# A change to a kernel

A Trainium2 kernel in raw Bass. Each change is traced through the code before it is run; then its result is given, and at the end why.

## The inputs

From the reference program:

~~~python
D_MODEL = 1024
BATCH = 1
SEQ = 512
DEPTH = 1
POOL_WINDOWS = (2, 4, 8, 16)
POOL_GROUPS = len(POOL_WINDOWS)
POOL_GROUP_DIM = D_MODEL // 16
POOL_WIDTH = POOL_GROUPS * POOL_GROUP_DIM
ATTN_PATTERNS = ((128, 1), (512, 4), (2048, 16))
N_ATTN_GROUPS = len(ATTN_PATTERNS)
HEAD_DIM = 64
HEADS_PER_GROUP = 4
N_ATTN_HEADS = N_ATTN_GROUPS * HEADS_PER_GROUP
ATTN_WIDTH = N_ATTN_HEADS * HEAD_DIM
ATTN_OUT_WIDTH = HEADS_PER_GROUP * HEAD_DIM
ROPE_THETA = 10000.0
BLOCK = 128
N_BRANCHES = 2
IN_WIDTH = POOL_WIDTH + 3 * ATTN_WIDTH + N_BRANCHES * D_MODEL
D_FF = ((8 * D_MODEL // 3 + 255) // 256) * 256
N_MOD = 9
EPS = 1e-6
DEPTH_2 = 2
N_MIXERS = 2
N_CONV_LAYERS = (DEPTH_2 + N_MIXERS - 1) // N_MIXERS
N_ATTN_LAYERS = DEPTH_2 // N_MIXERS
CONV_WIDTH = 3
N_HEADS = 16
KV_LATENT = 128
N_IDX_HEADS = 8
IDX_DIM = 64
TOPK_MAX = 256
Q_BLOCK = 128
ATTN_IN_WIDTH = N_HEADS * KV_LATENT + KV_LATENT + N_IDX_HEADS * IDX_DIM + IDX_DIM + N_IDX_HEADS
N_BUCKETS = 32
def setup_inputs(seed=0):
    out = dict(first_inputs(seed))
    for name, value in second_inputs(seed + 1).items():
        if name != "x":
            out[name + "_2"] = value
    return out
def setup_inputs(seed=0):
    import zlib
    import numpy as np
    out = dict(_drawn_inputs(seed))
    spreads = {}
    factors = {'g_norm_ffn1': 4.297,
     'g_norm_mix': 4.205,
     'pool_scale': 2.729,
     'g_norm_ffn2': 4.483,
     'kv_norm_g_2': 8.0,
     'kidx_ln_g_2': 8.0,
     'kidx_ln_b_2': 8.0,
     'router_bg_2': 6.78,
     'router_be_2': 8.0}
    for name, (base, spread) in spreads.items():
        noise = np.random.default_rng([zlib.crc32(name.encode()), seed]).standard_normal(out[name].shape)
        drawn = base * np.exp(spread * noise) if base else spread * noise
        out[name] = __import__('jax').numpy.asarray(drawn.astype(out[name].dtype))
    for name, factor in factors.items():
        out[name] = (out[name] * factor).astype(out[name].dtype)
    return out
~~~

## The kernel

This version passes the check below. Parts that the changes do not touch are left out, as marked.

~~~python
from contextlib import ExitStack
import numpy as np
import concourse.bass as bass
from concourse import mybir
F32 = mybir.dt.float32
I32 = mybir.dt.int32
U32 = mybir.dt.uint32
F32R = mybir.dt.float32r
ALU = mybir.AluOpType
ACT = mybir.ActivationFunctionType
AXX = mybir.AxisListType.X
P = 128
SEQ = 512
D = 1024
KT = D // P
# ... lines 16 to 30 left out
LATENT = 128
# ... lines 32 to 46 left out
ADA_FIRST = 8
# ... lines 48 to 60 left out
CC = {}
# ... lines 62 to 68 left out
def constants():
# ... lines 70 to 87 left out
    for tile in range(2):
        for half in range(2):
            w = 2 ** (1 + 2 * tile + half)
            at = CC["recip"] + tile * SEQ
            c[64 * half:64 * half + 64, at:at + SEQ] = (np.float32(1) / np.minimum(t + 1, w).astype(np.float32))[None]
# ... lines 93 to 102 left out
        self.eng, self.sem, self.n = eng, sem, 0
# ... lines 104 to 108 left out
def build(nc, A, out):
    with ExitStack() as ctx:
# ... lines 111 to 113 left out
        def sem(name):
            if name not in _sems:
                _sems[name] = ctx.enter_context(nc.semaphore(name))
            return _sems[name]
        H = sb("H", [P, KT, SEQ])
        HT = H[:].rearrange("p k s -> p (k s)").rearrange("p (t d) -> p t d", t=TT)
# ... lines 120 to 129 left out
        gates = sb("gates", [P, 24])
# ... lines 131 to 152 left out
        bank = [ctx.enter_context(nc.psum_tensor(f"bank{i}", [P, 512], F32)) for i in range(8)]
        ident = keep[:, CC["ident"]:CC["ident"] + P]
        causal = keep[:, CC["causal"]:CC["causal"] + P]
        before = keep[:, CC["before"]:CC["before"] + P]
# ... lines 157 to 161 left out
        def area(at, *shape):
            n = int(np.prod(shape))
            assert at + n <= 28544, (at, shape)
            v = arena[:, at:at + n]
# ... lines 166 to 170 left out
        def rounded(at, a, b):
            assert at + a * b <= 28544
            return parts[:, at:at + a * b].rearrange("p (a b) -> p a b", a=a)
# ... lines 174 to 186 left out
        STAGE = [SEL[:, h:h + 2].rearrange("p t d -> p (t d)").rearrange("p (k s) -> p k s", k=4) for h in (0, 2)]
        EARLY = (rounded(8192, 4, SEQ), rounded(10240, 4, SEQ))
# ... lines 189 to 269 left out
        VB = area(25600, 640)
        BKT = area(26240, 640)
        RB = area(26880, 16)
        W8 = area(26896, TT, 8)
        DS = area(26928, 512)
        ROW2 = area(27440, D)
        def query_bank(h):
            return bank[2 + h] if h < 2 else bank[4 + h % 4]
        def probs(u):
            qb, h = u // HEADS2, u % HEADS2
            return PT4[:, u // 4 % 2, 0:qb + 1, P * (h % 4):P * (h % 4) + P]
        RESID_BANKS = ((6, 7), (2, 3), (1, 4), (6, 7))
        def given_at(i):
            return [g for g in range(16) if 4 * g + 7 + g // 4 == i]
        def out_slot(name, q):
            return 4 * ((q + (name == "dsa_out")) % 2)
        def turned_banks(j, t):
            return tail_banks(t) if j == 1 else (bank[t], bank[4 + t])
        def out_first(name):
            return 4 if name in ("ffn0_out", "mix_out", "ffn1_out") else 0
        HALF_SUMS = (bank[4][:, 256:258], bank[7][:, 256:258])
# ... lines 291 to 303 stand in the diff
            at = (6, 0, 2, 4)[t]
            return bank[at], bank[at + 1]
        def ln_col(j, which, k):
            return col(("ln1_", "ln2_")[j % 2] + which, 8 * (j // 2) + k)
        def tall(w, c0, n):
            return w[:, c0:c0 + n].rearrange("(k p) n -> p k n", p=P)
        def flat(w, k0, nk, c0, n):
            return w[k0 * P:(k0 + nk) * P, c0:c0 + n].rearrange("(k p) n -> p k n", p=P)
        stream_a, stream_b = [], []
        def ffn_at(i, c):
            if i:
                return first["ffn1"] + 2 * c + (LATE_HERE if c else 0)
            return first["ffn0"] + (0 if c == 0 else 6 if c == 1 else 3 + 4 * c)
        def ada_of(c):
            a = ADA_FIRST + (0 if c == 0 else 1 + 2 * (c - 1))
            return list(range(a, a + {0: 1, 10: 3}.get(c, 2)))
        first = {}
        def outs(stream, name, w, kts):
            first[name] = len(stream)
            n = 0
            for half in range(2):
                for k0 in range(0, kts, 4):
                    n += 1
                    if name == "ffn0_out" and n == 3:
                        ada_chunks(2)
                    nk = min(4, kts - k0)
                    stream.append((flat(w, k0, nk, 512 * half, 512), nk, 512, name + "_used", n))
# ... lines 331 to 370 left out
        for j in range(4):
            for which, at in enumerate((1024, 2048, 0)):
                stream_a.append((tall(A["conv_w_in"], at + 256 * j, 256), KT, 256,
# ... lines 374 to 404 left out
        for which in "ab":
# ... lines 406 to 416 left out
        for name, which, ns in [
                ("ffn0", "a", [ffn_at(0, c) + w for c in range(FT // 2) for w in range(2)]),
                ("ffn0_out", "a", [first["ffn0_out"] + q + (2 if q > 1 else 0) for q in range(12)]),
                ("mix", "a", [mix_at[c] for c in (0, 1, 2, 3, 4, 5, 6, 8, 9)]),
                ("gates", "a", [mix_at[10 + g] for g in range(8)]),
                ("mix_out", "a", range(first["mix_out"], first["mix_out"] + 4)),
                ("ffn1", "a", [ffn_at(1, c) + w for c in range(FT // 2) for w in range(2)]),
                ("ffn1_out", "a", range(first["ffn1_out"], first["ffn1_out"] + 12)),
# ... lines 425 to 432 left out
        for name, m in (("ffn0", KT), ("ffn0_out", 2 * FT), ("mix", 2 * KT), ("mix_out", KT), ("ffn1", 2 * KT), ("ffn1_out", 2 * FT),
# ... lines 434 to 437 left out
        def high(i):
# ... lines 439 to 441 left out
            m, g = i - split_at["mix"], i - split_at["gates"]
# ... lines 443 to 459 left out
        def high_free(i):
            g = i - split_at["gates"]
# ... lines 462 to 470 left out
            if i == split_at["conv"] + 1:
                return ("t_low", tiles_at["ffn1_out"] + FT + 12)
# ... lines 473 to 484 left out
        def landed(eng, which, n, more=0):
            eng.wait_ge(sem(f"w_{slots[which][n]}"), 16 * count[which][n] + more)
        ATT = dict(mm=16, s=16, max=16, e=16, ri=16, p=16, tp=8, pt=8, pv=16, y=8)
        OUTS = ("ffn0_out", "mix_out", "ffn1_out", "conv_out", "dsa_out")
# ... lines 489 to 495 left out
        def _(sp):
            def load(which, n):
                src, nk, cols, _, _ = streams[which][n]
                slot = slots[which][n]
                if isinstance(src, list):
                    for piece, c0, c1 in src:
                        sp.dma_start(wview(slot, nk, cols)[:, :, c0:c1], piece).then_inc(sem(f"w_{slot}"), 16)
                    return
                sp.dma_start(wview(slot, nk, cols), src).then_inc(sem(f"w_{slot}"), 16)
# ... lines 505 to 525 left out
            for layer in range(2):
# ... lines 527 to 543 left out
                sp.wait_ge(sem(name + "_used"), 8 if layer else 4)
# ... lines 545 to 608 left out
            pool.wait_ge(sem("ffn0_out_used"), 12)
# ... lines 610 to 689 left out
        def _(act):
# ... lines 691 to 694 left out
            def evac(dst, src, s):
                A_(dst, src, ACT.Copy).then_inc(sem(s), 1)
# ... lines 697 to 702 left out
            def weights_high(i, j=None, more=0):
                which, n = splits[i]
                landed(act, which, n, more)
                if i >= WBUF and high_free(i):
                    s, v = high_free(i)
                    act.wait_ge(sem(s), v if j is None else j)
                buf, nk, cols = high(i)
                A_(buf, ring[:, slots[which][n], 0:nk * cols], ACT.Copy).then_inc(sem("w_high"), 1)
            def tile_high(dst, src):
                A_(dst, src, ACT.Copy).then_inc(sem("t_high"), 1)
            def out_high(name, kts, rhs, dst, ready, norm_no=None, staged=False):
                n = 2 * -(-kts // 4)
                for q in range(n):
# ... lines 716 to 719 left out
                    if (kts > KT or q < n // 2) and (q or not staged):
                        if kts > KT and q >= 2:
                            act.wait_ge(sem(name + "_used"), q - 1)
                        k0 = 4 * (q % (n // 2))
                        for k in range(k0, min(k0 + 4, kts)):
# ... lines 725 to 729 left out
                    if q == n // 2 + 1 and norm_no is not None:
                        squares(norm_no, range(4))
            def squares(i, tiles):
                for k in tiles:
                    act.wait_ge(sem("h"), H_AT[i] + k + 1)
                    A_(U[:, k], H[:, k], ACT.Square).then_inc(sem("squares"), 1)
# ... lines 736 to 942 left out
            def square(i, th, d):
                act.wait_ge(sem("h"), half_count(i, d, th))
                C = half_tokens(th)
                A_(U[:, 4 + d, C], H[:, 4 + d, C], ACT.Square).then_inc(sem("squares"), 1)
# ... lines 947 to 1004 left out
                act.wait_ge(sem("ffn0_out_used"), 12)
# ... lines 1006 to 1022 left out
            def halves_swapped(r, src):
                if r >= 2:
                    act.wait_ge(sem("rope"), r - 1)
                for at in range(0, P, 32):
                    A_(bank[4 + r % 2][at:at + 32, :], src[at ^ 32:(at ^ 32) + 32, :], ACT.Copy)
            for m in range(MIX):
                act.wait_ge(sem("mix_tile"), m + 1)
                src = bank[m % 4][:]
                if 6 <= m < 18:
                    halves_swapped(m - 6, bank[m % 4])
                if m < 4:
                    evac(V[:, 0, m], src[:, 0:256], "mix_evac")
                elif m < 6:
                    evac(PB[:, m - 4, 16:528], src, "mix_evac")
                elif m < 12:
                    act.wait_ge(sem("tables"), 2)
                    evac(Q[:, m - 6], src, "mix_evac")
                elif m < 18:
                    evac(K[:, m - 12], src, "mix_evac")
                else:
                    evac(V[:, 1:3, m - 18], src.rearrange("p (g n) -> p g n", g=2), "mix_evac")
                if m % 2 and 5 <= m < 18:
                    weights_high(split_at["mix"] + (m + 1) // 2)
            weights_high(split_at["gates"] + 1)
# ... lines 1047 to 1072 left out
            for p in range(1, 8):
# ... lines 1074 to 1077 left out
                if p < 7:
                    weights_high(split_at["gates"] + p + 1)
# ... lines 1080 to 1178 left out
        def _(dve):
            st = Steps(dve, sem("dve_step"))
            TSc, STT, TTn = nc.vector.tensor_scalar, nc.vector.scalar_tensor_tensor, nc.vector.tensor_tensor
# ... lines 1182 to 1186 left out
            def ada(n, a, r, more=0):
# ... lines 1188 to 1192 left out
                for k in range(KT):
# ... lines 1194 to 1196 left out
                    else:
                        if k % 2 == 0:
                            dve.wait_ge(sem("ada_step"), steps_before(a) + k)
                        i = STT(out=acc, in0=w[:, k], scalar=csil[:, k:k + 1], in1=acc, op0=ALU.mult, op1=ALU.add)
# ... lines 1201 to 1206 left out
                at = a * 8 - 8 * ADA_FIRST
                dst = ada_part[:, at:at + 8] if isinstance(a, int) else ada_part[:, bass.ds(at, 8)]
# ... lines 1209 to 1214 left out
            def modulated_gains(i):
                a = 24 * i
                g = PC[("g_ffn1", "g_mix", "g_ffn2")[i]]
                st.did(STT(out=gains[:, 8 * i:8 * i + 8], in0=mod[:, a + 8:a + 16], scalar=1.0,
                           in1=par[:, g:g + 8], op0=ALU.add, op1=ALU.mult))
            def modulated_gates(i):
                a = 24 * i
                st.did(TSc(gates[:, 8 * i:8 * i + 8], mod[:, a + 16:a + 24], (0.5, 1.0, 0.5)[i], None, ALU.mult))
            def weights_low(i, j=None):
                dve.wait_ge(sem("w_high"), (i if j is None else j) + 1)
                n = slots[splits[i][0]][splits[i][1]]
                buf, nk, cols = high(i)
                TTn(ring_low[:, n, 0:nk * cols], ring[:, n, 0:nk * cols], buf.bitcast(F32), ALU.subtract)\
                    .then_inc(sem("w_low"), 1)
            def tile_low(m, pair, at, src):
                dve.wait_ge(sem("t_high"), m + 1)
                TTn(pair[1][:, at], src, pair[0][:, at].bitcast(F32), ALU.subtract).then_inc(sem("t_low"), 1)
            def out_low(name, kts, rhs, pair, first_half, presum=None, idle={}, half_at=None, staged=False):
                n = 2 * -(-kts // 4)
                m = tiles_at[name]
# ... lines 1235 to 1241 stand in the diff
                        weights_low(split_at[name] + q)
                    if name != "mix_out" and (kts > KT or q < n // 2):
                        k0 = 4 * (q % (n // 2))
                        for k in range(k0, min(k0 + 4, kts)):
                            if q or not (staged or name == "dsa_out"):
                                tile_low(m, pair, out_slot(name, q) + k - k0, rhs(k))
                            m += 1
# ... lines 1249 to 1255 stand in the diff
                        TTn(U[:, 0], U[:, 0], U[:, 2], ALU.add).then_inc(sem("presum"), 1)
            def roots(i):
                dve.wait_ge(sem("root"), i + 1)
                seq(nc.vector.reciprocal(small[:, 52:56], small[:, 48:52]))
                for t in range(TT):
                    TSc(diag[:, t], ident, small[:, 52 + t:53 + t], None, ALU.mult).then_inc(sem("diag"), 1)
            def ffn(i):
                b, g, silu, base, s0 = sem("ffn_b"), sem("ffn_g"), sem("ffn_silu"), FT * i, split_at[f"ffn{i}"]
                def tile(j, r):
                    dve.wait_ge(silu, j + (base + 1))
                    dve.wait_ge(b, j + (base + 1))
                    dst = G[:, j] if isinstance(j, int) else G[:, bass.ds(j, 1)].rearrange("p a s -> p (a s)")
                    TTn(dst, bank[2 * (r % 2) + 1][:], dst, ALU.mult).then_inc(g, 1)
                def some_ada(c, it, which):
                    for m in which:
                        a = ada_of(c)[m]
                        now = a if it is None else it * 6 + a
                        ada(ada_at(c, m), now, a, 0 if it is None else it * 32)
                def late_ada(c):
                    for m in range(LATE_HERE):
                        a = ADA_FFN + (LATE_HERE if c else 0) + m
                        ada(ffn_at(1, c) + 2 + m, a, a)
                def out_ada(m):
                    ada(first["ffn0_out"] + 2 + m, ADA_FFN - 2 + m, ADA_FFN - 2 + m)
                def pair(c, it, s_next):
# ... lines 1281 to 1288 left out
                    for s in range(2):
                        if i == 0:
                            some_ada(c, it, range(1, n) if s else range(1))
                        if s_next[s] is not None:
                            weights_low(s_next[s], None if it is None else it * 6 + s_next[s])
                        j = 2 * c + s
                        tile(j if it is None else it * 6 + j, s)
# ... lines 1296 to 1303 left out
                with dve.Fori(0, 3) as it:
                    for r in range(3):
                        pair(1 + r, it, (s0 + 4 + 2 * r, s0 + 5 + 2 * r))
                pair(10, None, (s0 + 22, None))
                def modulation():
                    if i:
                        ada_mod(ADA_FFN, ADA_ALL)
                        dve.wait_ge(sem("ada_mod"), ADA_ALL)
                        modulated_gates(2)
                        st.wait()
                        return
                    ada_mod(ADA_FIRST, ADA_FFN)
                    dve.wait_ge(sem("ada_mod"), ADA_FFN)
                    modulated_gates(0)
                    modulated_gains(1)
                    modulated_gates(1)
                    modulated_gains(2)
                    st.wait()
                out_low(f"ffn{i}_out", FT, lambda k: G[:, k], UP,
                        lambda: gated_add(f"ffn{i}_out", 6, 16 * i, 0), 1 + 2 * i,
                        {4: modulation} if i else {2: lambda: out_ada(0), 3: lambda: out_ada(1), 4: angles, 5: modulation}, staged=True)
# ... lines 1325 to 1336 stand in the diff
                for t in range(2 * th, 2 * th + 2):
                    TSc(diag[:, t], ident, small[:, 52 + t:53 + t], None, ALU.mult).then_inc(sem("diag"), 1)
            def normed_half(i, th, n):
                k, C = TILES[i][n], half_tokens(th)
                if n == 0:
                    dve.wait_ge(sem("rstd"), 2 * i + th)
                gain = gains[:, 8 * i + k:8 * i + k + 1] if i < 3 else col("g_final", k)
                STT(out=U[:, k, C], in0=H[:, k, C], scalar=gain, in1=HALF_RSTD[th],
                    op0=ALU.mult, op1=ALU.mult).then_inc(sem("normed"), 1)
            def rest_half(i, th, n):
                k, C = TILES[i][n], half_tokens(th)
                dve.wait_ge(sem("t_high"), tiles_at[{2: "ffn1", 3: "conv"}[i]] + 8 * th + n + 1)
                part = UP[0][:, k, C].bitcast(F32)
                if i == 2:
                    x = STT(out=UP[1][:, k, C], in0=U[:, k, C], scalar=mod[:, 48 + k:49 + k], in1=part,
                            op0=ALU.add, op1=ALU.subtract)
                else:
                    x = TTn(UP[1][:, k, C], U[:, k, C], part, ALU.subtract)
                x.then_inc(sem("t_low"), 1)
            def norm_in_halves(i):
                for d in range(4):
# ... lines 1358 to 1415 left out
            def bank_ready(name, n, half, d):
                if half and d < 3:
                    dve.wait_ge(sem("out_bank"), OUT_BANK[name] + d + 1)
                else:
                    dve.wait_ge(sem(name + "_used"), n * (half + 1))
            def gated_add(name, n, gate, half):
                for d in range(4):
                    k = 4 * half + d
                    bank_ready(name, n, half, d)
                    STT(out=H[:, k], in0=bank[k ^ out_first(name)][:], scalar=gates[:, gate + k:gate + k + 1], in1=H[:, k],
                        op0=ALU.mult, op1=ALU.add).then_inc(sem("h"), 1)
            def deep_add(j, t, half, src):
                n = 4 * j + (4 + t if half else t) + 1
                h = HT[:, t, 512 * half:512 * half + 512]
                STT(out=h, in0=h, scalar=ALPHA, in1=src, op0=ALU.mult, op1=ALU.add).then_inc(sem("ht"), 1)
# ... lines 1431 to 1435 left out
            def normal(j, t):
                dve.wait_ge(sem("sd"), 4 * j + t + 1)
                seq(nc.vector.reciprocal(RS[:, t:t + 1], SD[:, t:t + 1]))
                if j == 1:
                    STT(out=NMR[:, t:t + 1], in0=MV[:, t, 0:1], scalar=-1.0, in1=RS[:, t:t + 1], op0=ALU.mult,
# ... lines 1441 to 1452 left out
            def stored(t):
# ... lines 1454 to 1458 left out
                for h in range(2):
                    C = slice(512 * h, 512 * h + 512)
                    st.did(STT(out=HT[:, t, C], in0=tail_banks(t)[h][:], scalar=mean, in1=ROWS[:, 2, C],
# ... lines 1462 to 1464 left out
                for C in (slice(0, D),) if t < 3 else (slice(0, 512), slice(512, D)):
                    STT(out=HT[:, t, C], in0=HT[:, t, C], scalar=RS[:, t:t + 1], in1=ROWS[:, 3, C], op0=ALU.mult, op1=ALU.add)\
# ... lines 1467 to 1500 left out
            def angles():
# ... lines 1502 to 1511 left out
                for c in (c1, c2, c3):
                    seq(STT(out=ang, in0=k1, scalar=-c, in1=ang, op0=ALU.mult, op1=ALU.add))
# ... lines 1514 to 1522 left out
            def vector(g):
# ... lines 1524 to 1528 left out
                if g % 2 == 0:
                    C = slice(2 * g, 2 * g + 4)
                    seq(STT(out=gains[:, C], in0=mod[:, c:c + 4], scalar=1.0, in1=par[:, PC["g_ffn1"] + 2 * g:PC["g_ffn1"] + 2 * g + 4],
                            op0=ALU.add, op1=ALU.mult))
            def first_low(i, part):
# ... lines 1534 to 1536 left out
                TTn(ring_low[:, n, C], ring[:, n, C], high(i)[0][:, C].bitcast(F32), ALU.subtract)\
                    .then_inc(sem(("opening", "w_low")[part]), 1)
            def normed(k):
                STT(out=U[:, k], in0=H[:, k], scalar=gains[:, k:k + 1], in1=bank[6][:],
                    op0=ALU.mult, op1=ALU.mult).then_inc(sem("normed"), 1)
            def rest_of(k):
                dve.wait_ge(sem("t_high"), tiles_at["ffn0"] + k + 1)
                STT(out=UP[1][:, k], in0=U[:, k], scalar=mod[:, k:k + 1], in1=UP[0][:, k].bitcast(F32),
# ... lines 1545 to 1548 left out
            for k in range(KT):
                dve.wait_ge(sem("x_tp"), k + 1)
                nc.vector.tensor_copy(H[:, k], bank[k % 4][:]).then_inc(sem("x_h"), 1)
                if k == 6:
                    dve.wait_ge(sem("keep"), 16)
                    roots(0)
            dve.wait_ge(sem("x_h"), KT)
            dve.wait_ge(sem("rstd"), 1)
            normed(0)
            vector(1)
            first_low(0, 0)
            rest_of(0)
            normed(1)
            rest_of(1)
            normed(2)
            first_low(1, 0)
            rest_of(2)
            normed(3)
            rest_of(3)
            first_low(0, 1)
            first_low(1, 1)
            vector(2)
            for k in range(4, KT):
                normed(k)
            vector(3)
# ... lines 1574 to 1579 stand in the diff
            weights_low(split_at["mix"] + 2)
            dve.wait_ge(sem("mix_const"), 48)
            for r in range(12):
                if r % 2 == 0:
                    weights_low(split_at["mix"] + 3 + r // 2)
                t = Q[:, r] if r < 6 else K[:, r - 6]
                dve.wait_ge(sem("mix_evac"), r + 7)
                st.did(TTn(RT[:, 0], t, cosT, ALU.mult))
                st.did(TTn(RT[:, 1], bank[4 + r % 2][:], sinT, ALU.mult))
                st.wait()
                TTn(t, RT[:, 0], RT[:, 1], ALU.add).then_inc(sem("rope"), 1)
                dve.wait_ge(sem("rope"), r + 1)
            weights_low(split_at["mix"] + 9)
            st.wait()
            dve.wait_ge(sem("pool_d"), 1)
            dve.wait_ge(sem("yp"), 2)
            def masked(p):
                c = p % CLASSES
                dve.wait_ge(sem("att_mm"), 2 * p + 2)
                if p >= 2:
                    dve.wait_ge(sem("att_tp"), p - 1)
                for s in range(2):
# ... lines 1602 to 1604 left out
                    st.did(STT(out=S[:, 0:512], in0=lo[:], scalar=HEAD ** -0.5, in1=band[:, c],
                               op0=ALU.mult, op1=ALU.add))
                    st.did(STT(out=S[:, 512:640], in0=hi[:, 0:P], scalar=HEAD ** -0.5, in1=causal,
                               op0=ALU.mult, op1=ALU.add))
                    STT(out=S[:, 640:768], in0=hi[:, P:2 * P], scalar=HEAD ** -0.5, in1=mod4,
# ... lines 1610 to 1625 left out
            weights_low(split_at["gates"] + 1)
            for p in range(8):
# ... lines 1628 to 1631 left out
                if 1 <= p < 7:
                    weights_low(split_at["gates"] + p + 1)
            mixed(7)
            dve.wait_ge(sem("att_y"), 8)
            dve.wait_ge(sem("mix_evac"), MIX + 16)
            dve.wait_ge(sem("mix_const"), 48)
            for d in range(KT):
                if d:
                    dve.wait_ge(sem("merged"), d)
                dve.wait_ge(sem("merge_ab"), d + 1)
                st.did(TTn(MG[:, d], bank[(2 * d) % 4][:], GT[:, d], ALU.mult))
                st.did(TTn(RT2[:], bank[(2 * d + 1) % 4][:], GT[:, 8 + d], ALU.mult))
                st.wait()
                TTn(MG[:, d], MG[:, d], RT2[:], ALU.add).then_inc(sem("merged"), 1)
                if d == 1:
                    weights_low(split_at["mix_out"])
                if d:
                    tile_low(tiles_at["mix_out"] + d - 1, UP_MIX, d - 1, MG[:, d - 1])
            tile_low(tiles_at["mix_out"] + KT - 1, UP_MIX, KT - 1, MG[:, KT - 1])
            out_low("mix_out", KT, lambda k: MG[:, k], UP_MIX, lambda: gated_add("mix_out", 2, 8, 0), 2)
            weights_low(split_at["ffn1"])
# ... lines 1653 to 1658 stand in the diff
            weights_low(split_at["conv"] + 2)
            st.did(nc.vector.memset(CU[:, :, 0:2], 0.0))
            st.wait()
            for d in range(KT):
                cu, cv = CU[:, d % 2], CV[:, d % 2]
                dve.wait_ge(sem("conv_cg"), d + 1)
                dve.wait_ge(sem("conv_h"), d + 1)
                TTn(cu[:, 2:SEQ + 2], conv_bank(d, 1)[:], CG[:, d % 2], ALU.mult).then_inc(sem("conv_u"), 1)
                dve.wait_ge(sem("conv_u"), d + 1)
                seq(TSc(cv, cu[:, 0:SEQ], col("conv_k", d), None, ALU.mult))
                seq(STT(out=cv, in0=cu[:, 1:SEQ + 1], scalar=col("conv_k", 8 + d), in1=cv, op0=ALU.mult, op1=ALU.add))
                seq(STT(out=cv, in0=cu[:, 2:SEQ + 2], scalar=col("conv_k", 16 + d), in1=cv, op0=ALU.mult, op1=ALU.add))
                if 2 <= d < 6:
                    tile_low(tiles_at["conv_out"] + d - 2, EARLY, d - 2, BC[:, d - 2])
                if d % 2:
                    for i in range(2 if d < 7 else 1):
                        weights_low(split_at["conv"] + 3 * (d // 2 + 1) + i)
                dve.wait_ge(sem("conv_b"), d + 1)
                TTn(BC[:, d], conv_bank(d, 2)[:], cv, ALU.mult).then_inc(sem("conv_bc"), 1)
                if d % 2 and d < 7:
                    weights_low(split_at["conv"] + 3 * (d // 2 + 1) + 2)
            def deep_out(name, n, j, half, tiles=range(TT)):
                for t in tiles:
# ... lines 1682 to 1687 left out
            def moe(l):
# ... lines 1689 to 1698 left out
                el, oh, tie, oh1, oh2, rest8 = [r[:, at:at + 32].rearrange("p (t e) -> p t e", t=TT)
                                                for at in (336, 368, 400, 432, 464, 496)]
                E0, E1, tmp = [r[:, at:at + 256].rearrange("p (t n) -> p t n", t=TT) for at in (528, 1792, 1536)]
# ... lines 1702 to 1727 left out
                seq(STT(out=rest8, in0=oh1, scalar=TAKEN, in1=el, op0=ALU.mult, op1=ALU.add))
# ... lines 1729 to 1744 left out
                def picked(i, now):
# ... lines 1746 to 1749 left out
                    for t in range(TT):
                        dve.wait_ge(made, i * 8 + (t + 1))
                        STT(out=OH[:, t], in0=lane, scalar=now[:, t:t + 1], in1=EQ[:, 1, t], op0=ALU.is_equal, op1=ALU.add)\
# ... lines 1753 to 1755 left out
                def pick_weights(i, now):
                    for t in range(TT):
                        TSc(EQ[:, 0, t], lane, now[:, t:t + 1], w0[:, t:t + 1], ALU.is_equal, ALU.mult).then_inc(made, 1)
                    for t in range(TT):
                        dve.wait_ge(made, i * 8 + (5 + t))
                        x = STT(out=WS[:, t], in0=EQ[:, 1, t], scalar=w1[:, t:t + 1], in1=EQ[:, 0, t], op0=ALU.mult, op1=ALU.add)
# ... lines 1762 to 1772 left out
                seq(STT(out=w0, in0=ex, scalar=1.0, in1=gden, op0=ALU.add, op1=ALU.mult))
# ... lines 1774 to 1804 left out
                STT(out=BASE[:, of_layer], in0=at_quad, scalar=float(QUAD), in1=before_it, op0=ALU.mult, op1=ALU.add)\
# ... lines 1806 to 1817 left out
                def rest(i):
                    for h in range(2):
                        dve.wait_ge(sem("turn_yh"), i * 2 + (h + 1))
                        STT(out=YL[:, h], in0=bank[4 + h][:], scalar=WL, in1=YH[:, h].bitcast(F32),
                            op0=ALU.mult, op1=ALU.subtract).then_inc(sem("turn_yl"), 1)
                def collect(i, start=False):
# ... lines 1824 to 1826 left out
                    for t in range(TT):
                        if start:
                            dve.wait_ge(sem("resid"), 8 * l + t + 1)
                        for h in range(2):
                            dve.wait_ge(sem("turn_f"), i * 8 + (2 * t + h + 1))
                            H_ = HT[:, t, 512 * h:512 * h + 512]
                            if start:
                                x = STT(out=H_, in0=H_, scalar=ALPHA, in1=bank[sum_bank(t, h)][:], op0=ALU.mult, op1=ALU.add)
# ... lines 1835 to 1878 left out
            for t in range(TT):
                at = 200 * (t % 2)
                st.did(nc.vector.tensor_copy(CKV[:, t], bank[6 + t // 2][:, at:at + LATENT]))
# ... lines 1882 to 1886 left out
            for t in range(TT):
                at = 200 * (t % 2) + LATENT
                st.did(nc.vector.tensor_copy(KI[:, t, 0:64], bank[6 + t // 2][:, at:at + 64]))
                st.did(TSc(W8[:, t], bank[6 + t // 2][:, at + 64:at + 72], IDX_HEADS ** -0.5, None, ALU.mult))
# ... lines 1891 to 1906 left out
            for t in range(TT):
                STT(out=CKV[:, t], in0=CKV[:, t], scalar=DS[:, 208 + t:209 + t], in1=kvg[:],
                    op0=ALU.mult, op1=ALU.mult).then_inc(sem("ckv"), 1)
            for t in range(TT):
                st.did(STT(out=KI[:, t, 0:64], in0=KI[:, t, 0:64], scalar=DS[:, 212 + t:213 + t], in1=lng[:],
# ... lines 1912 to 1920 left out
            for qb in range(1, TT):
                n = (qb + 1) * P
                acc = SM[:, qb - 1, 0:n]
                for h in range(IDX_HEADS):
# ... lines 1925 to 1928 left out
                    else:
                        STT(out=acc, in0=IR[:, m % 2, 0:n], scalar=w, in1=acc, op0=ALU.mult, op1=ALU.add)\
# ... lines 1931 to 1993 left out
        def _(pe):
# ... lines 1995 to 2003 left out
                landed(pe, "a", ada_first[a])
                if a >= 4:
                    pe.wait_ge(sem("ada_row"), a // 2 - 1)
                w = chunk("a", ada_first[a])
                for k in range(4):
                    x = mm(bank[4 + a // 2 % 2][32 * k:32 * k + 32, :], CZ[:, 4 * (a % 2) + k], w[:, k],
                           start=(a % 2 == 0), stop=(a % 2 == 1))
                x.then_inc(sem("ada_mm"), 1)
            def ada_sums(g):
                pe.wait_ge(sem("ada_row"), g + 1)
                if g:
                    pe.wait_ge(sem("ada_mod"), 2 * g)
                for q in range(4):
                    x = mm(bank[7][:, 4 * g + q:4 * g + q + 1], AROW[:, g % 2, P * q:P * q + P], ones[:, 0:1], start=True, stop=True)
                x.then_inc(sem("ada_sum"), 1)
            def rstd(i):
                for t in range(TT):
                    pe.wait_ge(sem("diag"), TT * i + t + 1)
                    x = mm(bank[6][:, P * t:P * t + P], ones[:], diag[:, t], start=True, stop=True)
                x.then_inc(sem("rstd"), 1)
# ... lines 2024 to 2030 stand in the diff
                        x = mm(HALF_SUMS[th][:, t - 2 * th:t - 2 * th + 1], U[:, k, P * t:P * t + P], ones[:, 0:1],
                               start=(k == 4 and t == 2 * th), stop=(k == KT - 1 and t == 2 * th + 1))
                if tiles[-1] == KT - 1:
                    x.then_inc(sem("sumsq"), 1)
            def half_rstd(i, th):
                for t in range(2 * th, 2 * th + 2):
                    pe.wait_ge(sem("diag"), TT * i + t + 1)
                    x = mm(HALF_RSTD[th][:, P * (t - 2 * th):P * (t - 2 * th) + P], ones[:], diag[:, t], start=True, stop=True)
                x.then_inc(sem("rstd"), 1)
            def pair_by_halves(i, parts_of, banks, chunks, ready):
                C = half_tokens(0)
                for which in range(2):
                    pe.wait_ge(sem("w_low"), chunks[which] + 1)
                for n, k in enumerate(TILES[i]):
                    pe.wait_ge(sem("t_low"), tiles_at[parts_of] + n + 1)
                    for s in range(2):
                        for which in range(2):
                            at = banks[s][which]
                            if n == 0:
                                pe.wait_ge(sem("h"), half_count(i, at, 1))
                            passes(bank[at][:, C], both(chunks[which]), (k, slice(P * s, P * s + P)),
# ... lines 2052 to 2090 left out
            def first_pair():
# ... lines 2092 to 2112 left out
                pe.wait_ge(sem("w_low"), 2)
# ... lines 2114 to 2121 left out
            def ffn(i):
                a, b, g, base, s0 = sem("ffn_a"), sem("ffn_b"), sem("ffn_g"), FT * i, split_at[f"ffn{i}"]
                def pair(c, r, it):
                    for s in range(2):
                        if it is not None or r > 0:
                            pe.wait_ge(g, c * 2 + (base + s - 1))
                        if s == 0 and it is None and r == 0:
                            pe.wait_ge(sem("w_low"), s0 + 2)
                        if it is None and r == s == 0:
# ... lines 2131 to 2136 left out
                        for which, sm in enumerate((a, b)) if it is not None or r + s else ():
                            if s == 0:
                                pe.wait_ge(sem("w_low"), c * 2 + (s0 + which + 1))
                            w = both(s0 + 2 * r + which)
                            for k in range(KT):
                                x = passes(bank[2 * s + which][:], w, (k, slice(P * s, P * s + P)),
                                           (UP[0][:, k], UP[1][:, k]), k == 0, k == KT - 1)
                            x.then_inc(sm, 1)
                if i:
                    pair_by_halves(2, "ffn1", ((0, 1), (2, 3)), (s0, s0 + 1), ("ffn_a", "ffn_b"))
                else:
                    first_pair()
                with pe.Fori(0, 3) as it:
                    for r in range(3):
                        pair(it * 3 + (1 + r), 1 + r, it)
                pair(10, 10, None)
                outproj(f"ffn{i}_out", FT, UP, 1 + 2 * i)
            def outproj(name, kts, x, norm_no=None):
                i, t = split_at[name], tiles_at[name]
                n = -(-kts // 4)
                def product(half, c, k, d, th=None):
                    q = half * n + c
                    at = 4 * (q % 2) + k - 4 * c
                    src = STAGE if name != "mix_out" and q == 0 else x
                    if th is None:
# ... lines 2162 to 2169 stand in the diff
                            pe.wait_ge(sem("t_low"), t + k + (kts if kts > KT else 0) + 1)
                            for d in range(4):
                                if k == 0 and th == 0:
                                    pe.wait_ge(sem("h"), H_AT[no] + d + 1)
                                last = product(1, c, k, d, th)
                    last.then_inc(sem(name + "_used"), 1)
                def last_by_halves(no, chunks):
                    for th in range(2):
                        if th:
                            half_sums(no, 0, (4, 0, 5))
                        for c in chunks:
                            tiles = range(4 * c, min(4 * c + 4, kts))
                            if th == 0:
                                pe.wait_ge(sem("w_low"), i + n + c + 1)
                            if c < n - 1:
                                for k in tiles:
# ... lines 2186 to 2191 stand in the diff
                                    if th and k == tiles[2]:
                                        half_rstd(no, 0)
                                if th:
                                    last.then_inc(sem(name + "_used"), 1)
                                continue
                            if th == 0:
                                pe.wait_ge(sem("t_low"), t + kts + (kts if kts > KT else 0))
                            for d in range(4):
                                for k in tiles:
                                    last = product(1, c, k, d, th)
                                last.then_inc(*((sem(name + "_used"), 1) if th and d == 3 else (sem("out_bank"), 1)))
                                if th and len(chunks) == 1 and d == 0:
                                    half_sums(no, 0, (6, 7))
                                if th and len(chunks) == 1 and d == 1:
                                    half_rstd(no, 0)
                for half in range(2):
                    for c in range(n):
                        tiles = range(4 * c, min(4 * c + 4, kts))
                        a0, a1 = {"ffn0_out": (ADA_FIRST, ADA_FFN), "ffn1_out": (ADA_FFN, ADA_ALL)}.get(name, (0, 0))
                        if a1 and half == 0 and c == (2 if norm_no == 3 else 4):
                            pe.wait_ge(sem("ffn_g"), FT * (1 + (name == "ffn1_out")))
                            ada_fold(a0, a1)
                        if a1 and half == 1 and c == 0:
                            pe.wait_ge(sem("ada_mod"), a1)
                        if half and norm_no is not None:
                            chunks = (n - 1,) if norm_no == 2 else (n - 2, n - 1)
                            if c in chunks:
# ... lines 2219 to 2227 stand in the diff
                                pe.wait_ge(sem("t_low"), t + k + (half * kts if kts > KT else 0) + 1)
                                for d in range(4):
                                    last = product(half, c, k, d)
                            last.then_inc(sem(name + "_used"), 1)
                            continue
                        pe.wait_ge(sem("t_low"), t + kts + (kts if kts > KT else 0))
                        for d in range(4):
                            for k in tiles:
                                last = product(half, c, k, d)
                            if d < 3:
                                last.then_inc(sem("out_bank"), 1)
                            else:
                                last.then_inc(sem(name + "_used"), 1)
            def token_output(name, kts, x, turn, logits):
                i, tl, n = split_at[name], tiles_at[name], kts // 4
                def product(half, c, k, t):
                    q = half * n + c
                    at = out_slot(name, q) + k - 4 * c
                    w = both(i + q)
                    src = EARLY if name == "conv_out" and c == 0 else x
                    for m, (a, b) in enumerate(((src[0], w[0]), (src[0], w[1]), (src[1], w[0]))):
                        last = mm(bank[4 * half + t][:], a[:, at, P * t:P * t + P], b[:, k - 4 * c, :],
                                  start=(k == m == 0), stop=(k == kts - 1 and m == 2))
                    return last
                def ready(half, c):
# ... lines 2253 to 2255 left out
                    pe.wait_ge(sem("w_low"), i + half * n + c + 1)
                    pe.wait_ge(sem("t_low"), tl + 4 * c + 4 + (kts if half and kts > KT else 0))
                for half, c in [(0, c) for c in range(n)] + [(1, c) for c in range(n - 2)]:
# ... lines 2259 to 2262 left out
                    last.then_inc(sem(name + "_used"), 1)
                for t in range(TT):
                    for c in (n - 2, n - 1):
# ... lines 2266 to 2269 left out
                        if t == TT - 1:
                            last.then_inc(sem(name + "_used"), 1)
# ... lines 2272 to 2274 left out
                        last.then_inc(sem("out_bank"), 1)
# ... lines 2276 to 2302 left out
            for th in range(2):
                for n, k in enumerate(TILES[1]):
                    pe.wait_ge(sem("u"), 8 * th + n + 1)
                    for t in range(2 * th, 2 * th + 2):
                        if n == 0:
                            pe.wait_ge(sem("h"), half_count(1, t, 1))
# ... lines 2309 to 2319 left out
            for m in range(4, MIX):
                pe.wait_ge(sem("mix_evac"), m - 3)
                if m < 18:
                    c, j = (m - 4) // 2, m % 2
                    pe.wait_ge(sem("w_low"), split_at["mix"] + c + 1)
# ... lines 2325 to 2329 left out
                else:
                    t = m - 18
                    pe.wait_ge(sem("w_low"), split_at["mix"] + 9)
                    lo = slots["a"][mix_at[8]]
                    for k in range(KT):
                        w = [v[:, at:at + 2, 256 * k:256 * k + 256] for v, at in ((WHM, 1), (ring_low, lo))]
# ... lines 2336 to 2354 left out
            def branch_gate(g):
                i = split_at["gates"] + g // 2
                pe.wait_ge(sem("w_low"), i + 1)
# ... lines 2358 to 2420 left out
            for j in range(4):
                for s in range(2):
# ... lines 2423 to 2425 left out
                    for which in range(3) if d >= 2 else (2,):
                        n = split_at["conv"] + 3 * j + which
                        pe.wait_ge(sem("w_low"), n + 1)
# ... lines 2429 to 2440 left out
            def moe(l):
# ... lines 2442 to 2531 left out
                def scatter(i, t, h, at):
                    for j, part in enumerate((YH, YL)):
                        x = mm(bank[at][:], OHT[:, P * t:P * t + P], part[:, h], start=(j == 0), stop=(j == 1))
# ... lines 2535 to 2605 left out
            def latent(t):
# ... lines 2607 to 2610 left out
                at = 200 * (t % 2)
                for k in range(KT):
                    x = mm(bank[6 + t // 2][:, at:at + 200], U[:, k, P * t:P * t + P], chunk("b", 0)[:, k],
# ... lines 2614 to 2618 left out
            for c in range(2):
# ... lines 2620 to 2623 left out
                for n in range(2):
                    pe.wait_ge(*((sem("w_high"), i + 1), (sem("w_low"), i + 1))[n])
# ... lines 2626 to 2637 left out
            pe.wait_ge(sem("w_low"), i + 1)
# ... lines 2639 to 2670 left out
            for h in range(2, HEADS2):
                i = split_at["dsa_q"] + h // 2
                pe.wait_ge(sem("w_low"), i + 1)
# ... lines 2674 to 2749 left out
~~~

## The check

Each version is built for the chip and then run in the instruction-level simulator with its race detector on. The run must end, and the outputs must be finite and agree with the reference within bounds. A version can fail by a data race, a semaphore race, a deadlock, NaN or inf, wrong values, a read of memory that it has not written, or a refusal by the build. The simulator fills memory that was never written with NaN and refuses most reads of bytes that still belong to an earlier tile. The race detector takes semaphore waits and drains, with what follows from them, as order. Queue order serves between TensorE's matmuls and transposes, except in the row-tile case below; on another engine it does not order a compute instruction's write after an earlier compute instruction's read, whatever the distance. It also counts as data races, when nothing orders them, two engines on one PSUM bank and 32-partition quadrant, reads included; two matmuls from different row tiles of one tiling mode into one bank and quadrant; and two Pool instructions in which different Q7 cores both read or both write the same 16 partitions, the cores being counted from each operand's start partition. A wait on an engine's compute instruction covers its earlier compute instructions. Most reads of SBUF or PSUM bytes last written under another tensor's name are refused, padding included.

## Change 1, to the kernel above

~~~diff
--- before.py
+++ after.py
@@ -291,13 +291,14 @@
         HALF_RSTD = (bank[5][:, 256:512], bank[6][:, 256:512])
         def conv_bank(d, which):
             return bank[{(0, 2): 4, (1, 1): 2}.get((d, which), 3 * (d % 2) + which)]
-        H_AT = {1: 0, 2: 12, 3: 24}
+        H_AT = {1: 0, 2: 16, 3: 28}
+        SQUARES = {1: 0, 2: 12, 3: 24}
         TILES = {1: tuple(range(KT)), 2: tuple(range(KT)), 3: (6, 7, 0, 1, 2, 3, 4, 5)}
         OUT_BANK = {"ffn0_out": 0, "mix_out": 7, "ffn1_out": 14, "conv_out": 21, "dsa_out": 24}
         def half_tokens(th):
             return slice(256 * th, 256 * th + 256)
         def half_count(i, d, th):
-            return H_AT[i] + 4 + 4 * th + d + 1
+            return H_AT[i] + (4 if i == 2 else 8) + 4 * th + d + 1
         def sum_bank(t, h):
             return (6 if t % 2 == 0 else 4) + h
         def tail_banks(t):
@@ -1235,7 +1236,7 @@
                 for q in range(n):
                     if q in idle:
                         idle[q]()
-                    by_halves = presum is not None
+                    by_halves = presum == 2
                     if q == (half_at or n // 2 + 1) and not by_halves:
                         first_half()
                     if q:
@@ -1249,7 +1250,7 @@
                     if by_halves and q == n // 2:
                         first_half()
                     if presum is not None and q == min(n // 2 + 2, n - 1):
-                        dve.wait_ge(sem("squares"), H_AT[presum] + 4)
+                        dve.wait_ge(sem("squares"), SQUARES[presum] + 4)
                         st.did(TTn(U[:, 0], U[:, 0], U[:, 1], ALU.add))
                         st.did(TTn(U[:, 2], U[:, 2], U[:, 3], ALU.add))
                         st.wait()
@@ -1325,12 +1326,20 @@
             def gated_half(i, th, d):
                 name, gate, whole = {1: ("ffn0_out", 0, 12), 2: ("mix_out", 8, 4), 3: ("ffn1_out", 16, 12)}[i]
                 n, k, C = 4 * th + d, 4 + d, half_tokens(th)
+                if i != 2:
+                    dve.wait_ge(sem("h"), H_AT[i] + 4 + d + 1)
                 if n < 7:
                     dve.wait_ge(sem("out_bank"), OUT_BANK[name] + n + 1)
                 else:
                     dve.wait_ge(sem(name + "_used"), whole)
                 STT(out=H[:, k, C], in0=bank[d + 4 * (1 - th)][:, 0:256], scalar=gates[:, gate + k:gate + k + 1], in1=H[:, k, C],
                     op0=ALU.mult, op1=ALU.add).then_inc(sem("h"), 1)
+            def gated_part(i):
+                name, gate = {1: ("ffn0_out", 0), 3: ("ffn1_out", 16)}[i]
+                dve.wait_ge(sem(name + "_used"), 10)
+                for k in range(4, KT):
+                    STT(out=H[:, k], in0=bank[k - 4][:], scalar=gates[:, gate + k:gate + k + 1], in1=H[:, k],
+                        op0=ALU.mult, op1=ALU.add).then_inc(sem("h"), 1)
             def half_roots(i, th):
                 dve.wait_ge(sem("root"), 2 * i + th)
                 seq(nc.vector.reciprocal(small[:, 52 + 2 * th:54 + 2 * th], small[:, 48 + 2 * th:50 + 2 * th]))
@@ -1574,6 +1583,7 @@
             for k in range(4, KT):
                 rest_of(k)
             ffn(0)
+            gated_part(1)
             first_norm_in_halves()
             weights_low(split_at["mix"] + 1)
             dve.wait_ge(sem("tables"), 2)
@@ -1653,6 +1663,7 @@
             weights_low(split_at["ffn1"] + 1)
             norm_in_halves(2)
             ffn(1)
+            gated_part(3)
             weights_low(split_at["conv"])
             weights_low(split_at["conv"] + 1)
             norm_in_halves(3)
@@ -2024,7 +2035,7 @@
             def half_sums(i, th, tiles):
                 for k in tiles:
                     if k:
-                        pe.wait_ge(sem("squares"), half_count(i, k - 4, th))
+                        pe.wait_ge(sem("squares"), SQUARES[i] + 4 * th + k + 1)
                     else:
                         pe.wait_ge(sem("presum"), i)
                     for t in range(2 * th, 2 * th + 2):
@@ -2162,8 +2173,9 @@
                         dst, C = bank[(4 * half + d) ^ out_first(name)][:], slice(0, SEQ)
                     else:
                         dst, C = bank[d + 4 * (1 - th)][:, 0:256], half_tokens(th)
+                    cut = 4 * (n - 2) if half and name in ("ffn0_out", "ffn1_out") else 0
                     return passes(dst, both(i + q), (k - 4 * c, slice(P * d, P * d + P)),
-                                  (src[0][:, at, C], src[1][:, at, C]), k == 0, k == kts - 1)
+                                  (src[0][:, at, C], src[1][:, at, C]), k in (0, cut), k in (cut - 1, kts - 1))
                 def chunk_by_halves(no, c):
                     for th in (1, 0) if c == 0 else (0, 1):
                         for k in range(4 * c, 4 * c + 4):
@@ -2186,6 +2198,8 @@
                                     if th == 0:
                                         pe.wait_ge(sem("t_low"), t + kts + k + 1)
                                     for d in range(4):
+                                        if k == tiles[0]:
+                                            pe.wait_ge(sem("h"), H_AT[no] + 4 * th + d + 1)
                                         last = product(1, c, k, d, th)
                                     if th and k == tiles[0]:
                                         half_sums(no, 0, (6, 7))
@@ -2219,9 +2233,10 @@
                                 if c == chunks[0]:
                                     last_by_halves(norm_no, chunks)
                                 continue
-                            pe.wait_ge(sem("w_low"), i + n + c + 1)
-                            chunk_by_halves(norm_no, c)
-                            continue
+                            if norm_no == 2:
+                                pe.wait_ge(sem("w_low"), i + n + c + 1)
+                                chunk_by_halves(norm_no, c)
+                                continue
                         pe.wait_ge(sem("w_low"), i + half * n + c + 1)
                         if half == 0 or c < n - 1:
                             for k in tiles:
~~~

### Trace

1. Hunks in order.
 - H_AT becomes {1:0, 2:16, 3:28}. A new SQUARES is {1:0, 2:12, 3:24}. half_count adds 8 (4 for i = 2). Semaphores h and squares.
 - out_low: by_halves is true only for presum 2, and the presum wait uses SQUARES.
 - gated_half gains an h wait for i = 1 and 3. New gated_part(i) waits the used semaphore at 10, reads banks 0 to 3 and updates H[:, 4..7].
 - gated_part(1) follows ffn(0), and gated_part(3) follows ffn(1).
 - half_sums waits on squares through SQUARES.
 - product gets `cut`, which changes start and stop.
 - last_by_halves gains an h wait at k == tiles[0].
 - chunk_by_halves is kept for norm 2 only. ffn outputs now take the full-width path for c = 0..3 of half 1.

2. Do the h counts agree? All printed h increments are on DVE. Norm 1: gated_add gives 4, gated_part 4, gated_half 8, so 16. Norm 2: 4 + 8 = 12, ending at 28. Norm 3: 16, ending at 44. H_AT fits. half_count(1,0,0) = 0+8+0+0+1 = 9, the first gated_half. half_count(1,3,1) = 16, the last. half_count(2,3,1) = 16+4+4+3+1 = 28. half_count(3,0,0) = 37, right after 28+8. The counts close.

3. Do the squares counts agree? ACT increments 4 whole squares and 8 halves per norm, 12 in all, so bases 0, 12, 24 are right. half_sums with k = 4, th = 0 waits SQUARES+5, the first half square. With k = 7, th = 1 it waits SQUARES+12. The old expression H_AT+4+4*th+(k-4)+1 gave the same numbers. ACT's square waits on h through half_count, which moved with h. Closed.

4. Does first_half move? FT is 22 for the ffn outputs, so six chunks per half and n = 12 in out_low. The old call sat at the end of q = 6. The new one is at `q == (half_at or n // 2 + 1)`, the start of q = 7, before weights_low(split+7). No idle entry has key 7, and presum fires at q = 8. The DVE sequence is therefore the same. gated_add waits used 6, which PE reaches after half 0 c = 5, needing only weights up to q = 5. ACT's squares at q = 7 come after that h in either arrangement.

5. Which banks does PE now use in half 1? n = 6, chunks = (4, 5), out_first = 4. For c = 0..3, dst is bank[(4+d)^4] = bank d, 512 columns. For th = 0 it is bank 4+d, columns 0:256; for th = 1, bank d, columns 0:256. Could columns 256:512 of banks 0 to 3 hold something live? HALF_SUMS lie in banks 4 and 7, HALF_RSTD in 5 and 6. Earlier ffn tiles in banks 0 to 3 are released by `pe.wait_ge(sem("ffn_g"), FT * ...)` before ada_fold. ada_fold's bank is left out, but half 1 c = 0 waits `ada_mod` at a1 first, as it did before the old first write there.

6. Do start and stop give two sound groups? cut = 4*(6-2) = 16. Half 1: start at k = 0 and 16, stop at 15 and 21. k = 0..15 accumulate in bank d. At k = 16 a fresh group opens in bank 4+d (th = 0) and then in bank d (th = 1). By the Trainium skill's PSUM page, first_mm clears the written bits of the whole bank, not just 256 columns. The left-over columns 256:512 are not accumulated again, and gated_half reads 0:256 only. In half 0 cut = 0, so `k in (0, 0)` and `k in (-1, 21)` match the old tests. mix_out likewise has cut 0 and stops at 7.

7. Is every reuse ordered? th = 0, k = 16, d waits H_AT+d+1: gated_add has read bank 4+d. th = 1, k = 16, d waits H_AT+4+d+1: gated_part's k = 4+d has read bank k-4 = d. Both waits precede the product that starts the new group. Later c = 5 products follow on PE's own queue into the same banks. A PSUM collision between two engines needs one bank and quadrant shared by them. While gated_part reads banks 0 to 3, PE can only be writing 4 to 7 until those waits pass.

8. Is half_sums still safe in bank 4? At th = 1 it starts with k = 4, waiting a square that follows gated_half(i,0,0), which read bank 4. The th = 0 groups are all finished by then, since `for th` is outside `for c`. HALF_RSTD[0] in bank 5 waits diag, after all four th = 0 adds. The order is unaltered.

9. Does used reach 10 at the right moment? Half 0 gives 6. Half 1 c = 0..3 each end with `last.then_inc(sem(name + "_used"), 1)`, giving 10. c = 4 gives 11 at th = 1, c = 5 gives 12. The old chunk_by_halves gave one each too, so slot releases keyed on used keep their numbers. gated_part's wait at 10 covers the k = 15 products of all four d. out_bank still counts 4 + 3 = 7.

10. Can it deadlock? DVE reaches gated_part after out_low through q = 11. ACT's q = 11 waits used 10, which PE reaches with weights up to q = 9 and their tiles, without needing gated_part. PE c = 4 th = 0 needs gated_add, at q = 7. th = 1 starts with half_sums, needing gated_half(i,0,0), which needs gated_part (used 10) and out_bank from th = 0. All of these precede it. gated_part(3) stands ahead of weights_low(conv) and needs nothing from conv. There is no cycle.

11. DVE hazards on H. gated_part writes H[:, 4..7]; gated_half reads and writes the same tiles, and `H_AT[i] + 4 + d + 1` waits for that write, as the vector page demands for a same-engine read after write. Norm 2's wait is skipped because it has no gated_part. Earlier reads of H by normed calls are followed by t_high waits in tile_low, and t_high follows ACT's use of normed results. ACT's whole squares touch H[:, 0..3] only. Gates come from modulation, closed by st.wait at q = 4 or 5.

12. Are the values right? Half 1 adds gate*(k 0..15) over 512 tokens, then gate*(k 16..21) by token halves. The sum is the old one with one extra fp32 rounding. In0 is one PSUM operand with SBUF in1, legal for VectorE.

13. After the ffn, mix tiles wait half_count(1,t,1) = 13+t, which is gated_half(1,1,t), so bank t is free. pair_by_halves waits 25+at for norm 2. Most of conv's TensorE lines are left out; a literal wait on h there would go stale, but none is printed.

14. Weighing: nothing printed fails. The riskiest access is PE reopening bank d at th = 1 over gated_part's read, closed by `pe.wait_ge(sem("h"), H_AT[no] + 4 * th + d + 1)`. The forecast is a pass, with any unprinted h and half_count uses as the remaining doubt.

Verdict before the run: it passes the check (chance of passing: 85 in 100).

### Result

The version passed the check. It also gave the right result on a Trainium2 chip.

## Why change 1 passed

A near version failed with a data race:

~~~text
RaceCondition: Single-core race (core 0)
READ(H) without proper synchronization with prior op WRITE(H) which is DVE instruction #429, but this READ is only synchronized with DVE instructions through #428.
Prior Instruction I-3884 : DVE TensorScalarPtr wait:S[ffn0_out_used]>=10 out=[dt.float32@H_set+2048:[[4096, 128], [1, 512]]] in=[dt.float32@bank0_set:[[512, 128], [1, 512]], dt.float32@gates_set+4:[[24, 128], [1, 1]], dt.float32@H_set+2048:[[4096, 128], [1, 512]]] op0=AluOpType.mult reverse0=False op1=AluOpType.add reverse1=False apply_transpose=False is_tensor_scalar_addr=False is_scalar_tensor_tensor=True is_tensor_tensor_scan=False negate_second_output=False  update:S[h]++1
[cut]
~~~

From that version to this one:

~~~diff
--- before.py
+++ after.py
@@ -293,4 +293,5 @@
             return bank[{(0, 2): 4, (1, 1): 2}.get((d, which), 3 * (d % 2) + which)]
         H_AT = {1: 0, 2: 16, 3: 28}
+        SQUARES = {1: 0, 2: 12, 3: 24}
         TILES = {1: tuple(range(KT)), 2: tuple(range(KT)), 3: (6, 7, 0, 1, 2, 3, 4, 5)}
         OUT_BANK = {"ffn0_out": 0, "mix_out": 7, "ffn1_out": 14, "conv_out": 21, "dsa_out": 24}
@@ -1250,5 +1251,5 @@
                         first_half()
                     if presum is not None and q == min(n // 2 + 2, n - 1):
-                        dve.wait_ge(sem("squares"), H_AT[presum] + 4)
+                        dve.wait_ge(sem("squares"), SQUARES[presum] + 4)
                         st.did(TTn(U[:, 0], U[:, 0], U[:, 1], ALU.add))
                         st.did(TTn(U[:, 2], U[:, 2], U[:, 3], ALU.add))
@@ -1326,4 +1327,6 @@
                 name, gate, whole = {1: ("ffn0_out", 0, 12), 2: ("mix_out", 8, 4), 3: ("ffn1_out", 16, 12)}[i]
                 n, k, C = 4 * th + d, 4 + d, half_tokens(th)
+                if i != 2:
+                    dve.wait_ge(sem("h"), H_AT[i] + 4 + d + 1)
                 if n < 7:
                     dve.wait_ge(sem("out_bank"), OUT_BANK[name] + n + 1)
@@ -2033,5 +2036,5 @@
                 for k in tiles:
                     if k:
-                        pe.wait_ge(sem("squares"), half_count(i, k - 4, th))
+                        pe.wait_ge(sem("squares"), SQUARES[i] + 4 * th + k + 1)
                     else:
                         pe.wait_ge(sem("presum"), i)
~~~

The riskiest place is the add into `H[:, 4..7]`, now split over two sets of VectorE instructions. `gated_part(i)` writes `H[:, k]` with k = 4..7 for chunks 0 to 3. `gated_half` then reads and writes the same tiles for the last two chunks. Its `out_bank` wait reaches TensorE products whose only wait on h, for th = 0, is `H_AT[no] + d + 1`, the `gated_add` updates; their `t_low` waits reach no further than the last `tile_low`, which VectorE issues just before `gated_part`. It therefore proves nothing about `gated_part`. The line that does is `dve.wait_ge(sem("h"), H_AT[i] + 4 + d + 1)`: h of 5 to 8 for norm 1, 33 to 36 for norm 3.

The near version lacked that line. Its prior write is `H_set+2048` with `gates_set+4`: tile 4, the first add of `gated_part(1)`. The reader is cut off, but it was ordered only through #428, one short of #429; it is likely `gated_half(1, 0, 0)`. The deciding rule, from the message and the check's description above, is that a VectorE read after a VectorE write needs a semaphore wait or an explicit drain, not queue order.

The PSUM side is kept by the other new wait, `H_AT[no] + 4 * th + d + 1`. With th = 1 it orders the group that reopens bank d behind `gated_part`'s read.

The trace in hindsight. The forecast was right. Step 11 decided it: it named the same-engine read after write on `H[:, 4..7]` and the h wait that orders it, which is what the near run reports missing. Step 7 closed the bank reuse. Recounted, h ends at 16, 28 and 44, used goes 6, 10, 11, 12, and out_bank adds 7. Steps 5 and 13 left open the bank of `ada_fold` and any h waits on unprinted lines; the simulator pass shows no fault there, and the correct chip run agrees.

To carry over. When a VectorE accumulation into SBUF is split into two read-modify-write instructions, check that the second waits on a semaphore count reached only after the first, because a wait on TensorE products may cover only an earlier VectorE instruction.
